# A change to a kernel

A Trainium2 kernel in raw Bass. Each change is traced through the code before it is run; then its result is given, and at the end why.

## The inputs

From the reference program:

~~~python
D_MODEL = 1024
BATCH = 1
SEQ = 256
DEPTH = 1
PLE_DIM = 256
D_POOL = 512
POOL_WINDOWS = (2, 4, 8, 16)
N_POOL_GROUPS = len(POOL_WINDOWS)
POOL_GROUP = D_POOL // N_POOL_GROUPS
D_ATTN = D_MODEL - D_POOL
N_HEADS = 8
HEAD_DIM = D_ATTN // N_HEADS
MOBA_BLOCK = 256
MOBA_TOPK = 3
Q_CHUNK = 32
NUM_BUCKETS = 32
MAX_DISTANCE = 128
D_FF = 2816
CONV_WIDTH = 3
EPS = 1e-6
D_IN = D_POOL + 3 * D_ATTN
DEPTH_2 = 2
N_MEM = 256
N_MIXERS = 3
HEAD_DIM_2 = 64
MIX_HEADS = 12
MIX_WIDTH = MIX_HEADS * HEAD_DIM_2
XA_HEADS = 4
XA_WIDTH = XA_HEADS * HEAD_DIM_2
OUT_IN = MIX_WIDTH + XA_WIDTH
ROPE_THETA = 500000.0
ROT_DIM = HEAD_DIM_2 // 4
LN_EPS = 1e-5
RMS_EPS = 1e-6
DEEPNORM_ALPHA = (2.0 * DEPTH_2) ** 0.25
DEEPNORM_BETA = (8.0 * DEPTH_2) ** -0.25
NSA_KV_HEADS = 4
NSA_GROUP = MIX_HEADS // NSA_KV_HEADS
NSA_KV_WIDTH = NSA_KV_HEADS * HEAD_DIM_2
CMP_LEN = 32
CMP_STRIDE = 16
CMP_HIDDEN = 128
SEL_BLOCK = 64
SEL_TOPK = 16
WINDOW = 512
NSA_QBLOCK = 32
MLA_Q_RANK = 256
def setup_inputs(seed=0):
    out = dict(first_inputs(seed))
    for name, value in second_inputs(seed + 1).items():
        if name != "x":
            out[name + "_2"] = value
    return out
def setup_inputs(seed=0):
    import zlib
    import numpy as np
    out = dict(_drawn_inputs(seed))
    spreads = {}
    factors = {'conv_b': 3.584,
     'nsa_cmp_pe_2': 6.227,
     'mla_q_norm_2': 8.0,
     'mla_kv_norm_2': 8.0,
     'moe_b_grp_2': 6.314,
     'moe_b_exp_2': 8.0}
    for name, (base, spread) in spreads.items():
        noise = np.random.default_rng([zlib.crc32(name.encode()), seed]).standard_normal(out[name].shape)
        drawn = base * np.exp(spread * noise) if base else spread * noise
        out[name] = __import__('jax').numpy.asarray(drawn.astype(out[name].dtype))
    for name, factor in factors.items():
        out[name] = (out[name] * factor).astype(out[name].dtype)
    return out
~~~

## The kernel

This version passes the check below. Parts that the changes do not touch are left out, as marked.

~~~python
from contextlib import ExitStack
import numpy as np
import concourse.bass as bass
from concourse import mybir
F32 = mybir.dt.float32
F32R = mybir.dt.float32r
I32 = mybir.dt.int32
ALU = mybir.AluOpType
ACT = mybir.ActivationFunctionType
AX = mybir.AxisListType
T, D = 256, 1024
KC = 8
# ... lines 13 to 16 left out
CAP = 64
NCMP = 15
# ... lines 19 to 28 left out
def constants():
    ident = np.eye(128, dtype=np.float32)
# ... lines 31 to 61 left out
C_ID, C_MASK, C_COK, C_INV, C_CNT, C_RANK, C_FLIP, C_UP, C_ONE, C_IOTA = 0, 128, 384, 414, 438, 502, 506, 634, 762, 890
# ... lines 63 to 68 left out
NHALF = 15
class Banks:
# ... lines 71 to 76 stand in the diff
            b = banks[i % len(banks)]
            self.at[stage, i] = (b, self.fills[b], self.drains[b])
            self.fills[b] += own
            self.drains[b] += 1
# ... lines 81 to 86 stand in the diff
        b, _, d = self.at[stage, i]
        return self.evac_sem[b], d
    def full(self, stage, i):
        b, f, _ = self.at[stage, i]
        return self.full_sem[b], f + 1
    def sem_full(self, stage, i):
        return self.full_sem[self.at[stage, i][0]]
    def sem_empty(self, stage, i):
        return self.evac_sem[self.at[stage, i][0]]
    def empty(self, stage, i):
        b, _, d = self.at[stage, i]
        return self.evac_sem[b], d + 1
    def all_empty(self, stage):
        last = {}
        for i in range(self.size[stage]):
            last[self.at[stage, i][0]] = self.empty(stage, i)
        return list(last.values())
# ... lines 104 to 106 left out
    def step(self, ins):
        self.n += 1
        ins.then_inc(self.sem, 1)
# ... lines 110 to 115 left out
def build(nc, ins, out, const, onehot, scratch):
    ctx = ExitStack()
    with ctx:
        def sb(name, shape, dt=F32):
            return ctx.enter_context(nc.sbuf_tensor(name, shape, dt))
# ... lines 121 to 129 left out
        s_act, s_dve = sem("s_act"), sem("s_dve")
# ... lines 131 to 141 left out
        s_kcz, s_rope, s_sgt, s_kcm, s_hid, s_kcr, s_cse, s_csx, s_pcn = (
# ... lines 143 to 149 left out
        psum = [ctx.enter_context(nc.psum_tensor(f"ps{i}", [128, 512], F32)) for i in range(8)]
        B = Banks(psum, [sem(f"s_full{i}") for i in range(8)], [sem(f"s_evac{i}") for i in range(8)])
        slots = []
# ... lines 153 to 159 left out
        with ExitStack() as same:
            hTr, yTr = (same.enter_context(nc.sbuf_tensor(n, [128, KC, T], F32R)) for n in ("hTr", "yTr"))
        hT = sb("hT", [128, KC, T])
        yT = sb("yT", [128, KC, T])
        z = sb("z", [128, 2, D])
        cst = sb("cst", [128, C_ALL])
        colv = sb("colv", [128, 112])
        gains = [sb(f"gain{i}", [128, D]) for i in range(2)]
# ... lines 168 to 176 stand in the diff
        wge = sb("wge", [128, 2, KC, 20])
        bge = sb("bge", [128, 2, 20])
        w2c = sb("w2c", [128, 2, 64])
        ident = cst[:, C_ID:C_ID + 128]
# ... lines 181 to 213 left out
        pj = ar(2 * 2600).rearrange("p (t n) -> p t n", t=2)
        qT2 = ar(6 * T).rearrange("p (c t) -> p c t", c=6)
        xqT = ar(2 * T).rearrange("p (c t) -> p c t", c=2)
        ksT = ar(5 * T).rearrange("p (c t) -> p c t", c=5)
        kwT = ar(5 * T).rearrange("p (c t) -> p c t", c=5)
        kvf = ar(4 * T)
# ... lines 220 to 232 stand in the diff
        gbcs = [z[:, 0, i * 256:i * 256 + 256] for i in range(2)]
        gT = z[:, 0, 512:768]
        tms = [z[:, 1, i * 256:i * 256 + 256] for i in range(3)]
        P4 = hT[:, :, :].rearrange("p c t -> p (c t)").rearrange("p (t e s) -> p t e s", t=2, e=16)
# ... lines 237 to 264 left out
        gmax, gs, m1, m2, rk = (sm(2) for _ in range(5))
# ... lines 266 to 271 left out
        tmp4 = [sm(96) for _ in range(4)]
        sgt = sm(72).rearrange("p (t n) -> p t n", t=2)
        hs = sm(2)
        hid = sm(120).rearrange("p (k n) -> p k n", k=2)
# ... lines 276 to 284 left out
        def cols(w, kc, n0, n):
            return (lambda a: a[:, 0:kc * n].rearrange("p (c n) -> p c n", c=kc),
                    w[:, n0:n0 + n].rearrange("(c p) n -> p c n", p=128))
        w_in, w_up, w_down, w_n = ins["w_in"][0], ins["w_up"][0], ins["w_down"][0], ins["nsa_w_in_2"][0]
        w_m, w_kv, w_o2 = ins["mla_w_in_2"][0], ins["mem_w_kv_2"], ins["w_out_2"]
        units, piece, name_of = [], [], {}
        def unit(name, parts, m=0, n=0):
            u = len(units)
            name_of[name] = u
            before = units[u - 3]["parts_so_far"] if u >= 3 else 0
            units.append(dict(parts=parts, parts_so_far=before + len(parts), pieces=(len(piece), len(piece) + n)))
            for j in range(n):
                piece.append((u, j, m))
        def by_cols(name, w, n0, n):
            unit(name, [cols(w, KC, n0, n)], 2 * n, KC // 2)
# ... lines 300 to 310 left out
        for u in range(6):
            n = min(4, NJ - 4 * u)
            unit(f"dn{u}", [(lambda a, n=n: a[:, 0:n * 1024].rearrange("p (c n) -> p c n", c=n),
                             w_down[u * 512:u * 512 + n * 128, :].rearrange("(c p) n -> p c n", p=128))], 1024, n)
        unit("ple", [(lambda a: a[:, 0:2048].rearrange("p (c n) -> p c n", c=2),
# ... lines 316 to 326 stand in the diff
        by_cols("ob0", w_o2[1], 0, 512)
        unit("uq", [(lambda a: a[:, 0:2304].rearrange("p (c n) -> p c n", c=2),
# ... lines 329 to 333 left out
        def loaded(name):
            u = name_of[name]
            return s_w[u % 3], 16 * units[u]["parts_so_far"]
        def first_piece(name):
            return units[name_of[name]]["pieces"][0]
        def used(p, c):
            return s_pc, 2 * p + 1 + c
# ... lines 341 to 357 left out
        for stage in ("rows", "rb", "pe"):
            B.work(stage, 1)
        for stage in ("q", "k", "v"):
            B.work(stage, 2, own=False)
        B.work("bt", 4)
        settled = {}
        def attention_tiles(a, jobs, pairs):
            settled[a] = list(B.drains)
# ... lines 366 to 370 left out
        for stage, n in (("memT", 4), ("mk0", 1), ("h2a", 2), ("mv0", 2), ("h2b", 2), ("mk1", 1), ("mv1", 2)):
# ... lines 372 to 374 left out
        B.plan("dn", 4, [4, 5, 6, 7], own=False)
        B.work("ple", 4)
        B.work("x2", 4)
# ... lines 378 to 389 stand in the diff
            for t in range(2):
                B.work(f"xr{i}{t}", 2)
                B.work(f"lg{i}{t}", 1)
            B.work(f"lt{i}", 1)
            B.work(f"ct{i}", 1)
            settled[f"moe{i}"] = list(B.drains)
# ... lines 396 to 399 left out
        for stage, n in (("xq2", 1), ("cq", 1), ("ck", 1)):
# ... lines 401 to 410 left out
        def pair_jobs(heads, make, p0=0):
# ... lines 412 to 427 left out
        def nsa(h, t):
            mk, w = msk(t)
            r, c, kv = 64 * (h % 2), h // 2, h // 3
# ... lines 431 to 452 left out
                j.update(J=count, q0=tiles[-1], todo=[(q, s) for q, sp in enumerate(j["S"]) for s in range(sp[2] // 128)])
                j["scale"] = [sp[4] for sp in j["S"]]
                tiles.append(tiles[-1] + len(j["S"]))
                count += 1
        Pr, Tr = [Pb[0], Pb[1], Pb[2], Lb[0]], [Tb[0], Tb[1], Tb[2], Lb[1]]
        def sync_program(e):
# ... lines 459 to 465 left out
            def load(name, wait=True):
                u = name_of[name]
                if wait and u >= 3:
                    e.wait_ge(*consumed(names[u - 3]))
                for dst, src in units[u]["parts"]:
                    e.dma_start(dst(slots[u % 3]), src).then_inc(s_w[u % 3], 16)
# ... lines 472 to 511 left out
            def expert_half(i, n):
                src = half_source(i, n)
                c = src.shape[1]
                dst = halves[n % NHALF].rearrange("p (c n) -> p c n", c=c)
                e.dma_start(dst, src).then_inc(s_wh[n % NHALF], 16)
            def expert_loads(i, held, after):
                s = s_m[i]
                for n in range(NHALF):
                    if n < 4 and n % 2 == 0:
                        e.wait_ge(*consumed(held[n // 2]))
                    elif n == 4:
                        e.wait_ge(s_pv, (48, 80)[i])
                    elif n == 9:
                        e.wait_ge(*consumed(held[2]))
                    elif n == 11:
                        e.wait_ge(s_pc, 2 * units[name_of[held[2]]]["pieces"][1])
                    expert_half(i, n)
                e.wait_ge(s_most, i + 1)
                n = e.value_load(most_i, min_val=0, max_val=T)
                with e.If(n <= CAP):
                    for n in range(NHALF, 96):
                        old = n - NHALF
                        e.wait_ge(s["wf"], 2 * (old // 4) + old % 4 // 2 + 1)
                        expert_half(i, n)
                    if after:
# ... lines 537 to 545 stand in the diff
                        if kind == "d":
                            e.wait_ge(s["dn"], 2 * p + 2)
                        else:
                            e.wait_ge(s["uf"], 8 * p + 8)
                        expert_half(i, n)
                    if after:
# ... lines 552 to 561 stand in the diff
            e.wait_ge(s_out, 32)
        def tensor_program(e):
            def claim(stage, i):
                sem_, n = B.free(stage, i)
                if n:
                    e.wait_ge(sem_, n)
                return B.ap(stage, i)
            def await_empty(*stages):
                for stage in stages:
                    for sem_, n in B.all_empty(stage):
                        e.wait_ge(sem_, n)
            def turn_row(stage, i0, t, src):
                for c in range(2):
                    bk = claim(stage, i0 + c)
                    for q in range(4):
                        kc = 4 * c + q
                        ins_ = e.transpose(bk[:, q * 128:q * 128 + 128], src[:, t, kc * 128:kc * 128 + 128], ident)
                    ins_.then_inc(B.sem_full(stage, i0 + c))
            def turn_cols(stage, src, c0, chunks, step=128):
                for c in range(0, chunks, 2):
                    bk = claim(stage, c // 2)
                    m = min(2, chunks - c)
                    for q in range(2 * m):
                        cc = c0 + (c + q // 2) * step
                        ins_ = e.transpose(bk[:, q * 128:q * 128 + 128], src[:, q % 2, cc:cc + 128], ident)
                    ins_.then_inc(B.sem_full(stage, c // 2))
            def mem_k(i):
                e.wait_ge(*loaded(f"mk{i}"))
# ... lines 590 to 596 left out
            def mem_v(i):
                e.wait_ge(*loaded(f"mv{i}"))
# ... lines 599 to 605 left out
            def three(o, l, r, first, last, group=False):
                for i, (a, b) in enumerate(((0, 0), (0, 1), (1, 0))):
                    ins_ = e.matmul(o, l[a], r[b], start=first and i == 0, stop=last and i == 2, skip_group_check=group)
                return ins_
# ... lines 610 to 624 stand in the diff
                    pc = cut(p0 + j)
                    for c in range(2):
# ... lines 627 to 635 left out
            def out_proj(stage, pair, p0):
                tok3(stage, 0, pair, 512, p0)
                bks = [claim(stage, 2 + t) for t in range(2)]
                for t in range(2):
                    for j in range(4):
                        pc = cut(p0 + 4 + j)
                        for q in range(2):
                            ins_ = three(bks[t][:, :], [a[:, 2 * j + q, t * 128:t * 128 + 128] for a in pair],
                                         [a[:, q * 512:q * 512 + 512] for a in pc], j == 0 and q == 0, j == 3 and q == 1)
                    ins_.then_inc(s_pc, 7 if t else 1)
# ... lines 646 to 653 stand in the diff
                        if u >= 2:
# ... lines 655 to 674 left out
                    if u >= 3:
                        two = jobs[2 * u - 6:2 * u - 4]
# ... lines 677 to 682 stand in the diff
                        mm = [[(j["v"][q][s], Tr[j["J"] % 4][:, o * 128:o * 128 + 128]) for o, (q, s) in enumerate(j["todo"])]
# ... lines 684 to 694 left out
            await_empty("h1")
            h1 = (hTr, yTr)
# ... lines 697 to 699 left out
            e.transpose(bk[:, 0:NROWS], rows[0:NROWS, :], ident[0:NROWS, 0:NROWS]).then_inc(B.sem_full("rows", 0))
# ... lines 701 to 704 left out
            e.transpose(bk[:, 0:32], pes[0:32, :], ident[0:32, 0:32]).then_inc(B.sem_full("pe", 0))
# ... lines 706 to 743 left out
            def down_rows(j, outs):
                pc = cut(p0 + j)
# ... lines 746 to 757 left out
            e.wait_ge(*loaded("ple"))
            await_empty("p")
# ... lines 760 to 770 left out
            await_empty("x2")
            out_proj("pg", h1, first_piece("pg0"))
            for t in range(2):
# ... lines 774 to 782 stand in the diff
                    bk = claim("kc", i)
                    m = min(2, 5 - c)
                    for q in range(2 * m):
# ... lines 786 to 814 stand in the diff
                for c in range(6):
# ... lines 816 to 823 stand in the diff
                bk = claim("pt", c)
                for q in range(4):
# ... lines 826 to 831 stand in the diff
            def experts(i):
                s = s_m[i]
                for t in range(2):
                    e.wait_ge(s_x[t], 4 + 2 * i)
                    turn_row(f"xr{i}{t}", 0, t, x)
                    await_empty(f"xr{i}{t}")
# ... lines 838 to 842 left out
                await_empty(f"lg{i}0", f"lg{i}1")
# ... lines 844 to 868 left out
            def few_tokens(i, s):
                def gather(p):
                    e.wait_ge(s["pl"], 1 if p == 0 else 2)
                    for hf in range(2):
                        for c in range(4):
                            for t in range(2):
                                kc = 4 * hf + c
# ... lines 876 to 1051 left out
        def vector_program(e):
            own, root, hi, job_tile = Own(s_dve), Tally(), Tally(), Tally()
            def settle():
                e.wait_ge(s_dve, own.n)
            def evac(stage, i, dst, src, scale=None, full=None):
                e.wait_ge(*(full or B.full(stage, i)))
                if scale is None:
                    e.tensor_copy(dst, src).then_inc(B.sem_empty(stage, i))
                else:
                    e.tensor_scalar(dst, src, scale, None, ALU.mult).then_inc(B.sem_empty(stage, i))
# ... lines 1062 to 1068 left out
            def cut(p0, p1):
                for p in range(p0, p1):
                    u, j, m = piece[p]
                    phi, plo = pieces[p % 4]
                    e.wait_ge(s_cast, p + 1)
                    e.tensor_tensor(plo[:, 0:m], slots[u % 3][:, j * m:j * m + m], phi[:, 0:m].bitcast(F32),
                                    ALU.subtract).then_inc(s_cut)
# ... lines 1076 to 1120 left out
            def rope(x1, x2, k, lo, hi_, heads, tmp, p=128):
                n = hi_ - lo
                c, s = trig[0:p, 0, k, lo:hi_], trig[0:p, 1, k, lo:hi_]
                for _ in heads:
                    c, s = c.unsqueeze(1), s.unsqueeze(1)
                c, s = c.broadcast_to([p, *heads, n]), s.broadcast_to([p, *heads, n])
                settle()
                e.tensor_tensor(tmp[0], x1, c, ALU.mult)
                e.tensor_tensor(tmp[1], x2, s, ALU.mult)
                e.tensor_tensor(tmp[2], x1, s, ALU.mult)
                own.step(e.tensor_tensor(tmp[3], x2, c, ALU.mult))
                settle()
                own.step(e.tensor_tensor(x1, tmp[0], tmp[1], ALU.subtract))
                return e.tensor_tensor(x2, tmp[2], tmp[3], ALU.add)
            def attention(a, out_dst):
                jobs = attn[a]
                n = len(jobs) // 2
                for u in range(n + 4):
                    if u < n:
                        ms = mrs[jobs[2 * u]["J"] // 2 % 2]
                        for i in (2 * u, 2 * u + 1):
# ... lines 1142 to 1148 left out
                            b, L = psum[2 * (u % 2) + j["half"]], Pr[J % 4]
# ... lines 1150 to 1156 left out
                    if 1 <= u <= n:
# ... lines 1158 to 1163 left out
                        for j in two:
                            P = Pr[j["J"] % 4]
# ... lines 1166 to 1291 left out
            e.wait_ge(*B.empty("ple", 3))
            for o in range(4):
                t, hf = o // 2, o % 2
                half = slice(hf * 512, hf * 512 + 512)
                e.wait_ge(*B.empty("pg", 2 * hf + t))
# ... lines 1297 to 1299 left out
                else:
                    own.step(ins_)
                    settle()
                    ins_ = e.tensor_tensor(x[:, t, half], x[:, t, half], sgm[:, t, half], ALU.add)
                    if hf:
# ... lines 1305 to 1337 stand in the diff
                wt = B.ap("kt", 0)[64 * q:64 * q + 64, 0:75].rearrange("p (h n) -> p h n", h=5)
                for c in range(3):
# ... lines 1340 to 1345 stand in the diff
                e.wait_ge(*B.full("cs", t))
                e.scalar_tensor_tensor(p3, B.ap("cs", t)[:, 0:180].rearrange("p (h n) -> p h n", h=12), -1.0,
                                       cbias[:, t, :].unsqueeze(1).broadcast_to([128, 12, NCMP]), ALU.mult,
                                       ALU.add).then_inc(B.sem_empty("cs", t))
                e.wait_ge(*B.empty("cs", t))
                if t:
                    e.wait_ge(s_csx, 1)
                own.step(e.tensor_reduce(cms[:, 0, :], p3, AX.X, ALU.max))
# ... lines 1354 to 1359 stand in the diff
                if t:
                    e.wait_ge(s_pcn, 1)
                own.step(e.tensor_tensor(p3, p3, cok[:, t, :].unsqueeze(1).broadcast_to([128, 12, NCMP]), ALU.mult))
# ... lines 1363 to 1369 left out
                e.wait_ge(s_sgt, 1)
                own.step(e.tensor_tensor(cms[:, 3, :], cms[:, 2, :], sgt[:, t, :].rearrange("p (h b) -> p h b", b=3)[:, :, 0],
                                         ALU.mult))
                settle()
                e.tensor_tensor(p3, p3, cms[:, 3, :].unsqueeze(2).broadcast_to([128, 12, NCMP]), ALU.mult).then_inc(s_pcn)
# ... lines 1375 to 1388 stand in the diff
                settle()
                own.step(e.tensor_tensor(c4, src, mx.unsqueeze(2).broadcast_to([128, 2, 4]), ALU.is_equal))
# ... lines 1391 to 1396 left out
            def experts(i):
# ... lines 1398 to 1401 left out
                e.wait_ge(*B.full(f"lt{i}", 0))
                e.wait_ge(s_small, 16 * 11)
                b = B.ap(f"lt{i}", 0)
                e.tensor_tensor(lg, b[:, 0:40].rearrange("p (t n) -> p t n", t=2),
                                bge[:, i, :].unsqueeze(1).broadcast_to([128, 2, 20]), ALU.add).then_inc(B.sem_empty(f"lt{i}", 0))
                e.wait_ge(*B.empty(f"lt{i}", 0))
# ... lines 1408 to 1460 left out
            def few_tokens(i, s):
                def places(e0, e1):
                    n = e1 - e0
                    for t in range(2):
                        io = cst[:, C_IOTA:C_IOTA + CAP].unsqueeze(1).broadcast_to([128, n, CAP])
                        pt = pos[:, t * 16 + e0:t * 16 + e1].unsqueeze(2).broadcast_to([128, n, CAP])
# ... lines 1467 to 1530 left out
            def project(n):
# ... lines 1532 to 1535 left out
                if part == 2:
                    e.wait_ge(*B.full("mt0", 1))
                evac(f"mp{n}", 1, qk[:, 1, :, :], B.ap(f"mp{n}", 1)[:, 0:384].rearrange("p (h d) -> p h d", h=4))
                for t in range(2):
                    e.wait_ge(*B.empty(f"mp{n}", t))
# ... lines 1541 to 1543 left out
            def turned_heads(n):
                part, kind = n // 2, n % 2
                dst, h0 = (qT3, kT3)[kind], 4 * part + 2
# ... lines 1547 to 1550 left out
                if n >= 2:
                    turned_heads(n - 2)
# ... lines 1553 to 1559 stand in the diff
            def settle():
                e.wait_ge(s_act, own.n)
            def evac(stage, i, dst, src, scale=None, full=None):
                e.wait_ge(*(full or B.full(stage, i)))
                if scale is None:
                    e.copy(dst, src).then_inc(B.sem_empty(stage, i))
                else:
                    e.mul(dst, src, scale).then_inc(B.sem_empty(stage, i))
            def high(stage, i, dst, src, scale=None, full=None):
                e.wait_ge(*(full or B.full(stage, i)))
                if scale is None:
                    e.copy(dst, src).then_inc(s_hi)
                else:
                    e.mul(dst, src, scale).then_inc(s_hi)
# ... lines 1574 to 1577 left out
            def cast(p0, p1):
                for p in range(p0, p1):
                    u, j, m = piece[p]
                    if j == 0:
                        e.wait_ge(s_w[u % 3], 16 * units[u]["parts_so_far"])
                    if p >= 4:
                        e.wait_ge(s_pc, 2 * (p - 4) + 2)
                    e.copy(pieces[p % 4][0][:, 0:m], slots[u % 3][:, j * m:j * m + m]).then_inc(s_cast)
# ... lines 1586 to 1594 left out
            def attention(a, out_dst):
                jobs = attn[a]
                n = len(jobs) // 2
                for u in range(n + 4):
                    if u < n:
                        ms = mrs[jobs[2 * u]["J"] // 2 % 2]
                        for i in (2 * u, 2 * u + 1):
                            j = jobs[i]
                            J, nq = j["J"], len(j["S"])
                            P = Pr[J % 4]
# ... lines 1605 to 1665 left out
            for u in range(NJ // 2):
# ... lines 1667 to 1679 left out
                for j in (2 * u, 2 * u + 1):
                    e.wait_ge(*B.empty("up", j))
                    e.copy(h2h[:, j, :], gbs[j % 3]).then_inc(s_h2h)
# ... lines 1683 to 1696 left out
            for i in range(4):
                t, hf = i % 2, i // 2
                e.wait_ge(*(used(p0 + 3, t) if hf == 0 else (s_pc, 2 * p0 + (16 if t else 9))))
                e.activation(sgm[:, t, hf * 512:hf * 512 + 512], B.ap("pg", i)[:, :],
                             ACT.Sigmoid).then_inc(B.sem_empty("pg", i))
# ... lines 1702 to 1712 stand in the diff
                    i = 3 * kv + c // 2
                    m, lo = min(2, 5 - c), 1 if c == 0 else 0
                    e.wait_ge(*B.full("kc", i))
                    wt = B.ap("kc", i)[:, 0:m * 256].rearrange("p (c t) -> p c t", c=m)
                    ins_ = e.copy(X[0:64, c + lo - 1:c + m - 1, :], wt[0:64, lo:m, :])
# ... lines 1718 to 1748 stand in the diff
                    evac(f"xr{i}0", c, hT[:, 4 * c:4 * c + 4, 0:128],
# ... lines 1750 to 1839 left out
            def turned_heads(n):
                part, kind = n // 2, n % 2
                dst, h0 = (qT3, kT3)[kind], 4 * part
# ... lines 1843 to 1854 left out
        def pool_program(e):
# ... lines 1856 to 1882 left out
            for g in range(4):
                src = uT[:, g, :]
                for k in range(g + 1):
                    sh = 1 << k
                    dst = (pA, pB)[k % 2]
# ... lines 1888 to 1913 left out
            def add_shift(gain_loads, n):
                e.wait_ge(s_zg, n)
                e.wait_ge(s_g[1], 16 * gain_loads)
# ... lines 1917 to 1920 left out
            for hf in range(2):
                half = slice(hf * 512, hf * 512 + 512)
                e.wait_ge(s_gm, hf + 1)
# ... lines 1924 to 1931 stand in the diff
                e.drain()
                e.memset(X[:, 4, :], 0.0)
                e.drain()
                e.tensor_copy(X[:, 4, 0:32:2], peT[:, kv * 16:kv * 16 + 16]).then_inc(s_kcz)
                e.drain()
                e.memset(X[64:128, 0:4, T - 1:T], 0.0).then_inc(s_kcz)
            e.drain()
            e.memset(kcB, 0.0).then_inc(s_kcz)
            for a in (0, 320):
                e.drain()
                e.memset(kcp[:, a:a + 64], 0.0).then_inc(s_kcz)
            e.drain()
            e.memset(hs, 0.0).then_inc(s_kcz)
# ... lines 1945 to 2044 left out
~~~

## The check

Each version is built for the chip and then run in the instruction-level simulator with its race detector on. The run must end, and the outputs must be finite and agree with the reference within bounds. A version can fail by a data race, a semaphore race, a deadlock, NaN or inf, wrong values, a read of memory that it has not written, or a refusal by the build. The simulator fills memory that was never written with NaN and refuses most reads of bytes that still belong to an earlier tile. The race detector takes semaphore waits and drains, with what follows from them, as order. Queue order serves between TensorE's matmuls and transposes, except in the row-tile case below; on another engine it does not order a compute instruction's write after an earlier compute instruction's read, whatever the distance. It also counts as data races, when nothing orders them, two engines on one PSUM bank and 32-partition quadrant, reads included; two matmuls from different row tiles of one tiling mode into one bank and quadrant; and two Pool instructions in which different Q7 cores both read or both write the same 16 partitions, the cores being counted from each operand's start partition. A wait on an engine's compute instruction covers its earlier compute instructions. Most reads of SBUF or PSUM bytes last written under another tensor's name are refused, padding included.

## Change 1, to the kernel above

~~~diff
--- before.py
+++ after.py
@@ -71,6 +71,7 @@
     def __init__(self, psum, full, evac):
         self.psum, self.full_sem, self.evac_sem = psum, full, evac
         self.fills, self.drains, self.at, self.turn, self.size = [0] * 8, [0] * 8, {}, 0, {}
+        self.turn_side = 0
     def plan(self, stage, n, banks, own=True):
         self.size[stage] = n
         for i in range(n):
@@ -81,6 +82,9 @@
     def work(self, stage, n, own=True):
         self.plan(stage, n, [(self.turn + i) % 4 for i in range(4)], own)
         self.turn = (self.turn + n) % 4
+    def side(self, stage, n):
+        self.plan(stage, n, [4 + (self.turn_side + i) % 4 for i in range(4)])
+        self.turn_side = (self.turn_side + n) % 4
     def ap(self, stage, i):
         return self.psum[self.at[stage, i][0]]
     def free(self, stage, i):
@@ -168,9 +172,9 @@
         with ExitStack() as same:
             h2h, h2l = (same.enter_context(nc.sbuf_tensor(n, [128, NJ, T], F32R)) for n in ("h2h", "h2l"))
         arena = sb("arena", [128, 12360])
-        Lb = [sb(f"L{i}", [128, 512]) for i in range(2)]
-        Pb = [sb(f"P{i}", [128, 512]) for i in range(3)]
-        Tb = [sb(f"PT{i}", [128, 512]) for i in range(3)]
+        ring = sb("ring", [128, 4096])
+        Pb, Tb = ([ring[:, b + i * 512:b + i * 512 + 512] for i in range(3)] for b in (0, 2048))
+        Lb = [ring[:, b:b + 512] for b in (1536, 3584)]
         small = sb("small", [128, 1600])
         mkT = sb("mkT", [128, 2, 2, T])
         mv = sb("mv", [128, 2, 2, T])
@@ -220,13 +224,13 @@
         kcp = ar(384)
         kcm = [kcp[:, 64:320].rearrange("p (h d) -> p h d", h=4), ar(256).rearrange("p (h d) -> p h d", h=4)]
         pc3 = [ar(180).rearrange("p (h n) -> p h n", h=12) for _ in range(2)]
-        kvX = [a[:, 0:5, :] for a in (hT, yT)]
+        kvX = [ring[:, i * 1280:i * 1280 + 1280].rearrange("p (c t) -> p c t", c=5) for i in range(2)]
         PcT = [z[:, h // 4, (h % 4) * T:(h % 4) * T + T] if h < 8 else kvf[:, (h - 8) * T:(h - 7) * T] for h in range(12)]
         PcT2 = [z[:, c // 2, (c % 2) * 512:(c % 2) * 512 + 512].rearrange("p (h t) -> p h t", h=2) if c < 4
                 else kvf[:, (c - 4) * 512:(c - 3) * 512].rearrange("p (h t) -> p h t", h=2) for c in range(6)]
         xgs = [arena[:, i * 1024:i * 1024 + 1024] for i in range(2)]
         yes = [yT[:, 4 * i:4 * i + 4, :].rearrange("p c t -> p (c t)") for i in range(2)]
-        halves = [slots[i][:, h * 2048:h * 2048 + 2048] for i in (1, 0) for h in range(2)]
+        halves = [slots[i][:, h * 2048:h * 2048 + 2048] for i in range(2) for h in range(2)]
         halves += [arena[:, 2048 + i * 2048:4096 + i * 2048] for i in range(5)]
         halves += [slots[i][:, h * 2048:h * 2048 + 2048] for i in (2, 3, 4) for h in range(2)]
         bts = [b[:, h:h + 256] for b in (Pb[2], Tb[0], Tb[1], Tb[2]) for h in (0, 256)]
@@ -316,11 +320,14 @@
                       ins["w_ple"][0].rearrange("(c p) n -> p c n", p=128))])
         for c in range(2):
             by_cols(f"pg{c}", ins["w_ple_gate"][0], c * 512, 512)
-        for c in range(6):
-            by_cols(f"n{c}", w_n, c * 512, 512 if c < 5 else 36)
-        by_cols("oa0", w_o2[0], 0, 512)
+        for c in (1, 2, 0):
+            by_cols(f"n{c}", w_n, c * 512, 512)
         unit("cmp", [(lambda a, kv=kv: a[:, kv * 2048:kv * 2048 + 2048].rearrange("p (c h) -> p c h", c=16),
                       ins["nsa_cmp_w1_2"][0, kv].rearrange("(c p) h -> p c h", p=128)) for kv in range(2)])
+        for c in (4, 3):
+            by_cols(f"n{c}", w_n, c * 512, 512)
+        unit("n5", [cols(w_n, KC, 2560, 36)], KC * 36, 1)
+        by_cols("oa0", w_o2[0], 0, 512)
         by_cols("oa1", w_o2[0], 512, 512)
         by_cols("m0", w_m, 0, 512)
         by_cols("m1", w_m, 512, 160)
@@ -378,12 +385,9 @@
         B.work("pg", 4, own=False)
         B.work("x3", 4)
         B.work("n", 12, own=False)
-        B.work("kc", 6)
-        for kv in range(2):
-            B.work(f"ch{kv}", 1)
-            B.work(f"cc{kv}", 1)
-        for stage, n in (("qt", 3), ("kt", 1), ("cs", 2), ("ks", 3), ("kw", 3), ("xq", 1), ("pt", 6)):
-            B.work(stage, n)
+        for stage, n in (("kc", 6), ("ks", 3), ("ch0", 1), ("ch1", 1), ("qt", 3), ("cc0", 1), ("cc1", 1), ("kt", 1), ("cs", 2),
+                         ("kw", 3), ("xq", 1), ("pt", 6)):
+            B.side(stage, n)
         attention_tiles(1, 32, 8)
         B.work("oa", 4, own=False)
         def moe_tiles(i):
@@ -537,9 +541,9 @@
                         e.wait_ge(s["wf"], 43)
                         load(after[2], False)
                         e.wait_ge(s["wf"], 46)
+                        load(after[0], False)
+                        e.wait_ge(s["wf"], 47)
                         load(after[1], False)
-                        e.wait_ge(s["wf"], 47)
-                        load(after[0], False)
                 with e.Else():
                     for n in range(NHALF, 96):
                         kind, p = BLOCKS[(n - NHALF) // 4]
@@ -552,10 +556,10 @@
                         e.wait_ge(s["dn"], 16)
                         for name in after:
                             load(name, False)
-            expert_loads(0, ("cmp", "oa0", "oa1"), ("m0", "m1", "ob0"))
+            expert_loads(0, ("n5", "oa0", "oa1"), ("m0", "m1", "ob0"))
             for name in ("uq", "ukv", "ob1"):
                 load(name)
-            expert_loads(1, ("ukv", "uq", "ob1"), ())
+            expert_loads(1, ("uq", "ukv", "ob1"), ())
             for t in range(2):
                 e.wait_ge(s_x[t], 7)
                 e.dma_start(out[0, t * 128:t * 128 + 128, :], x[:, t, :]).then_inc(s_out, 16)
@@ -610,15 +614,19 @@
             def cut(p):
                 e.wait_ge(s_cut, p + 1)
                 return [a[:, 0:piece[p][2]] for a in pieces[p % 4]]
-            def tok3(stage, i0, pair, n, p0):
-                bks = [claim(stage, i0 + t) for t in range(2)]
-                for j in range(4):
+            def tok3_steps(bks, pair, n, p0, steps, each=2):
+                for j in steps:
                     pc = cut(p0 + j)
                     for t in range(2):
-                        for q in range(2):
-                            ins_ = three(bks[t][:, 0:n], [a[:, 2 * j + q, t * 128:t * 128 + 128] for a in pair],
-                                         [a[:, q * n:q * n + n] for a in pc], j == 0 and q == 0, j == 3 and q == 1)
+                        for q in range(each):
+                            c = each * j + q
+                            ins_ = three(bks[t][:, 0:n], [a[:, c, t * 128:t * 128 + 128] for a in pair],
+                                         [a[:, q * n:q * n + n] for a in pc], c == 0, c == KC - 1)
                         ins_.then_inc(s_pc)
+            def two_banks(stage, i0):
+                return [claim(stage, i0 + t) for t in range(2)]
+            def tok3(stage, i0, pair, n, p0):
+                tok3_steps(two_banks(stage, i0), pair, n, p0, range(4))
             def feat3(stage, i0, pair, n, chunk, p0):
                 bks = [claim(stage, i0 + c) for c in range(2)]
                 for j in range(4):
@@ -646,8 +654,8 @@
             def attention(a):
                 jobs = attn[a]
                 n = len(jobs) // 2
-                for b, d in enumerate(settled[a]):
-                    e.wait_ge(B.evac_sem[b], d)
+                for b in range(4):
+                    e.wait_ge(B.evac_sem[b], settled[a][b])
                 for u in range(n + 3):
                     if u < n:
                         two = jobs[2 * u:2 * u + 2]
@@ -677,6 +685,8 @@
                         t = two[0]["t"]
                         if t == 0:
                             claim(f"o{a}", two[0]["pair"])
+                        if a == 1 and u == 3:
+                            await_empty("pt")
                         ob = B.ap(f"o{a}", two[0]["pair"])
                         for i in (2 * u - 6, 2 * u - 5):
                             e.wait_ge(*B.empty(f"t{a}", i))
@@ -774,9 +784,11 @@
                 e.wait_ge(s_x[t], 3)
                 turn_row("x3", 2 * t, t, x)
             await_empty("x3")
-            for c in range(6):
-                tok3("n", 2 * c, h1, 512 if c < 5 else 36, first_piece(f"n{c}"))
-            await_empty("n")
+            tok3("n", 0, h1, 512, first_piece("n1"))
+            tok3("n", 2, h1, 512, first_piece("n2"))
+            tok3("n", 4, h1, 512, first_piece("n0"))
+            for i in range(4):
+                e.wait_ge(*B.empty("n", i))
             for kv in range(2):
                 for c in range(0, 5, 2):
                     i = 3 * kv + c // 2
@@ -786,29 +798,42 @@
                         c0 = 704 + kv * 256 + (c + q // 2) * 64
                         ins_ = e.transpose(bk[:, q * 128:q * 128 + 128], pj[:, q % 2, c0:c0 + 128], ident)
                     ins_.then_inc(B.sem_full("kc", i))
-            e.wait_ge(*loaded("cmp"))
-            e.wait_ge(s_kcz, 8)
-            await_empty("kc")
-            for kv in range(2):
+            e.wait_ge(s_rope, 2)
+            turn_cols("ks", pj, 1280 - 64, 5, 64)
+            def hidden(kv):
                 wv = slot_of("cmp")[:, kv * 2048:kv * 2048 + 2048].rearrange("p (c h) -> p c h", c=16)
                 bk = claim(f"ch{kv}", 0)
                 for c in range(16):
                     ins_ = e.matmul(bk[:, 0:75].rearrange("p (h n) -> p h n", h=5), wv[:, c, :],
                                     kvX[kv][:, :, 2 * c:2 * c + 225:16], start=(c == 0), stop=(c == 15))
                 ins_.then_inc(B.sem_full(f"ch{kv}", 0))
+            def compressed(kv):
                 e.wait_ge(*B.empty(f"ch{kv}", 0))
                 bk = claim(f"cc{kv}", 0)
                 for h in range(4):
                     ins_ = e.matmul(bk[0:NCMP, h * 64:h * 64 + 64], hid[:, kv, h * 15:h * 15 + 15], w2c[:, kv, :],
                                     start=True, stop=True)
                 ins_.then_inc(B.sem_full(f"cc{kv}", 0))
-            e.wait_ge(s_rope, 2)
+            bks, p0 = two_banks("n", 6), first_piece("n4")
+            tok3_steps(bks, h1, 512, p0, range(3))
+            e.wait_ge(*loaded("cmp"))
+            e.wait_ge(s_kcz, 8)
+            await_empty("kc")
+            hidden(0)
+            tok3_steps(bks, h1, 512, p0, range(3, 4))
+            hidden(1)
+            e.wait_ge(s_rope, 4)
             turn_cols("qt", pj, 0, 6)
+            compressed(0)
+            compressed(1)
+            bks, p0 = two_banks("n", 8), first_piece("n3")
+            tok3_steps(bks, h1, 512, p0, range(2))
             bk = claim("kt", 0)
             e.wait_ge(s_kcr, 1)
             for h in range(5):
                 ins_ = e.transpose(bk[:, h * 15:h * 15 + 15], kcp[0:NCMP, h * 64:h * 64 + 128], ident[0:NCMP, 0:NCMP])
             ins_.then_inc(B.sem_full("kt", 0))
+            tok3_steps(bks, h1, 512, p0, range(2, 4))
             await_empty("qt", "kt")
             for t in range(2):
                 bk = claim("cs", t)
@@ -816,8 +841,11 @@
                     ins_ = e.matmul(bk[:, c * 30:c * 30 + 30], qT2[:, c, t * 128:t * 128 + 128],
                                     kcB[:, c // 3, c % 3, :, :].rearrange("p q n -> p (q n)"), start=True, stop=True)
                 ins_.then_inc(B.sem_full("cs", t))
-            turn_cols("ks", pj, 1280 - 64, 5, 64)
+            tok3_steps(two_banks("n", 10), h1, 36, first_piece("n5"), range(1), KC)
+            e.wait_ge(s_rope, 6)
             turn_cols("kw", pj, 1792 - 64, 5, 64)
+            for i in range(10, 12):
+                e.wait_ge(*B.empty("n", i))
             turn_cols("xq", pj, 2340, 2)
             e.wait_ge(s_pcn, 2)
             for c in range(6):
@@ -826,6 +854,7 @@
                     h, t = 2 * c + q // 2, q % 2
                     ins_ = e.transpose(bk[0:NCMP, q * 128:q * 128 + 128], pc3[t][:, h, :], ident)
                 ins_.then_inc(B.sem_full("pt", c))
+            await_empty("ks", "kw", "xq", "cc1")
             attention(1)
             await_empty("o1")
             out_proj("oa", (yTr, hTr), first_piece("oa0"))
@@ -1305,33 +1334,42 @@
                         ins_.then_inc(s_x[1])
             for t in range(2):
                 turned_low("x3", 2 * t, t, (hTr, yTr))
-            for c in range(6):
-                p0 = first_piece(f"n{c}")
-                cut(p0 + 4, p0 + 8)
-                n = 512 if c < 5 else 36
-                evac("n", 2 * c + 1, pj[:, 1, c * 512:c * 512 + n], B.ap("n", 2 * c + 1)[:, 0:n], None, used(p0 + 3, 1))
-            for sem_, n in B.all_empty("n"):
-                e.wait_ge(sem_, n)
-            e.wait_ge(*B.full("kc", 5))
+            def second_row(i, c, n, last):
+                evac("n", i, pj[:, 1, c * 512:c * 512 + n], B.ap("n", i)[:, 0:n], None, used(last, 1))
+            def rope_heads(t, b0, heads):
+                hh = pj[:, t, b0:b0 + heads * 64].rearrange("p (h d) -> p h d", h=heads)
+                tq = [a[:, 0:8 * heads].rearrange("p (h d) -> p h d", h=heads) for a in tmp4]
+                rope(hh[:, :, 0:8], hh[:, :, 8:16], t, 0, 8, [heads], tq).then_inc(s_rope)
+            p0 = first_piece("n1")
+            cut(p0 + 4, p0 + 8)
+            second_row(1, 1, 512, p0 + 3)
+            p0 = first_piece("n2")
+            cut(p0 + 4, p0 + 8)
+            second_row(3, 2, 512, p0 + 3)
+            p0 = first_piece("n0")
+            cut(p0 + 4, p0 + 6)
             e.wait_ge(s_trig, 1)
             for t in range(2):
-                h12 = pj[:, t, 0:768].rearrange("p (h d) -> p h d", h=12)
-                tq = [a.rearrange("p (h d) -> p h d", h=12) for a in tmp4]
-                own.step(rope(h12[:, :, 0:8], h12[:, :, 8:16], t, 0, 8, [12], tq))
-                for b0 in (1280, 1792):
-                    h4 = pj[:, t, b0:b0 + 256].rearrange("p (h d) -> p h d", h=4)
-                    tk = [a[:, 0:32].rearrange("p (h d) -> p h d", h=4) for a in tmp4]
-                    ins_ = rope(h4[:, :, 0:8], h4[:, :, 8:16], t, 0, 8, [4], tk)
-                    if b0 == 1280:
-                        own.step(ins_)
-                    else:
-                        ins_.then_inc(s_rope)
-                        e.wait_ge(s_rope, t + 1)
+                e.wait_ge(*B.empty("n", 2 + t))
+                rope_heads(t, 1280, 4)
+                e.wait_ge(s_rope, 1 + t)
+            cut(p0 + 6, p0 + 8)
+            second_row(5, 0, 512, p0 + 3)
+            p0 = first_piece("n4")
+            cut(p0 + 4, p0 + 5)
+            for t in range(2):
+                e.wait_ge(*B.empty("n", t))
+                e.wait_ge(*B.empty("n", 4 + t))
+                rope_heads(t, 0, 12)
+                e.wait_ge(s_rope, 3 + t)
+            cut(p0 + 5, p0 + 8)
+            second_row(7, 4, 512, p0 + 3)
             evac("qt", 1, qT2[:, 2:4, :], B.ap("qt", 1)[:, :].rearrange("p (c t) -> p c t", c=2), -0.125)
-            for kv in range(2):
-                e.wait_ge(*B.empty(f"cc{kv}", 0))
+            e.wait_ge(*B.empty("cc0", 0))
             tk = [a[0:NCMP, 0:32].rearrange("p (h d) -> p h d", h=4) for a in tmp4]
             rope(kcm[0][0:NCMP, :, 0:8], kcm[0][0:NCMP, :, 8:16], 2, 0, 8, [4], tk, NCMP).then_inc(s_kcr)
+            p0 = first_piece("n3")
+            cut(p0 + 4, p0 + 5)
             e.wait_ge(*B.full("kt", 0))
             e.wait_ge(s_kcz, 8)
             for q in range(2):
@@ -1340,6 +1378,13 @@
                     h = (2 * c + q) // 3 + 1 - q
                     ins_ = e.tensor_copy(kcB[64 * q:64 * q + 64, :, c, q, :], wt[:, h:h + 3:2, :])
             ins_.then_inc(B.sem_empty("kt", 0))
+            cut(p0 + 5, p0 + 7)
+            second_row(9, 3, 512, p0 + 3)
+            e.wait_ge(s_kcr, 1)
+            for t in range(2):
+                e.wait_ge(*B.empty("n", 8 + t))
+                rope_heads(t, 1792, 4)
+                e.wait_ge(s_rope, 5 + t)
             settle()
             for t in range(2):
                 p3 = pc3[t]
@@ -1354,6 +1399,7 @@
                 settle()
                 e.tensor_tensor(p3, p3, cms[:, 0, :].unsqueeze(2).broadcast_to([128, 12, NCMP]),
                                 ALU.subtract).then_inc(s_csx)
+            second_row(11, 5, 36, first_piece("n5"))
             for t in range(2):
                 p3 = pc3[t]
                 e.wait_ge(s_cse, t + 1)
@@ -1375,14 +1421,14 @@
             for c in (1, 3, 5):
                 evac("pt", c, PcT2[c][0:NCMP, :, :], B.ap("pt", c)[0:NCMP, :].rearrange("p (h t) -> p h t", h=2))
             attention(1, 0)
-            def mixed(stage, unit0, gain_loads, p0):
-                cut(p0 + 4, p0 + 8)
+            def mixed(stage, gain_loads, p0, ahead):
+                cut(p0 + ahead, p0 + 8)
                 for t in range(2):
                     add_stats(stage, t, t, 0, used(p0 + 3, t))
                 for t in range(2):
                     add_stats(stage, 2 + t, t, 1, (s_pc, 2 * p0 + (16 if t else 9)))
                     layer_norm(t, gain_loads)
-            mixed("oa", "oa0", 3, first_piece("oa0"))
+            mixed("oa", 3, first_piece("oa0"), 2)
             def first_max(dst, src, mx):
                 settle()
                 own.step(e.tensor_reduce(mx, src, AX.X, ALU.max))
@@ -1553,7 +1599,7 @@
             turned_heads(4)
             turned_heads(5)
             attention(2, 0)
-            mixed("ob", "ob0", 5, first_piece("ob0"))
+            mixed("ob", 5, first_piece("ob0"), 4)
             experts(1)
         def scalar_program(e):
             own, squares = Own(s_act), Tally()
@@ -1702,11 +1748,22 @@
             cast(p0 + 8, p0 + 12)
             for t in range(2):
                 turned_high("x3", 2 * t, t, hTr)
-            for c in range(6):
+            def first_row(i, c, n, last):
+                evac("n", i, pj[:, 0, c * 512:c * 512 + n], B.ap("n", i)[:, 0:n], None, used(last, 0))
+            def keys(stage, dst):
+                for c in (0, 2, 4):
+                    m = min(2, 5 - c)
+                    evac(stage, c // 2, dst[:, c:c + m, :], B.ap(stage, c // 2)[:, 0:m * 256].rearrange("p (c t) -> p c t", c=m))
+            def hidden(kv):
+                e.wait_ge(*B.full(f"ch{kv}", 0))
+                b = B.ap(f"ch{kv}", 0)
+                own.step(e.copy(hs[:, kv:kv + 1], b[:, 60:61]))
+                settle()
+                e.activation(hid[:, kv, :], b[:, 0:60], ACT.Silu, bias=hs[:, kv:kv + 1]).then_inc(B.sem_empty(f"ch{kv}", 0))
+            for i, c in ((0, 1), (2, 2), (4, 0)):
                 p0 = first_piece(f"n{c}")
                 cast(p0 + 4, p0 + 8)
-                n = 512 if c < 5 else 36
-                evac("n", 2 * c, pj[:, 0, c * 512:c * 512 + n], B.ap("n", 2 * c)[:, 0:n], None, used(p0 + 3, 0))
+                first_row(i, c, 512, p0 + 3)
             for kv in range(2):
                 X = kvX[kv]
                 for c in range(0, 5, 2):
@@ -1718,31 +1775,35 @@
                     if c < 4:
                         ins_ = e.copy(X[64:128, c:c + 2, 0:T - 1], wt[64:128, :, 1:T])
                     ins_.then_inc(B.sem_empty("kc", i))
-            for sem_, n in B.all_empty("n"):
-                e.wait_ge(sem_, n)
-            e.activation(sgt, pj[:, :, 2304:2340], ACT.Sigmoid).then_inc(s_sgt)
-            for kv in range(2):
-                e.wait_ge(*B.full(f"ch{kv}", 0))
-                b = B.ap(f"ch{kv}", 0)
-                own.step(e.copy(hs[:, kv:kv + 1], b[:, 60:61]))
-                settle()
-                e.activation(hid[:, kv, :], b[:, 0:60], ACT.Silu, bias=hs[:, kv:kv + 1]).then_inc(B.sem_empty(f"ch{kv}", 0))
-                evac(f"cc{kv}", 0, kcm[kv][0:NCMP, :, :], B.ap(f"cc{kv}", 0)[0:NCMP, 0:256].rearrange("p (h d) -> p h d", h=4))
+            p0 = first_piece("n4")
+            cast(p0 + 4, p0 + 6)
+            keys("ks", ksT)
+            cast(p0 + 6, p0 + 7)
+            hidden(0)
+            cast(p0 + 7, p0 + 8)
+            first_row(6, 4, 512, p0 + 3)
+            hidden(1)
             for i in (0, 2):
                 evac("qt", i, qT2[:, 2 * i:2 * i + 2, :], B.ap("qt", i)[:, :].rearrange("p (c t) -> p c t", c=2), -0.125)
+            for kv in range(2):
+                evac(f"cc{kv}", 0, kcm[kv][0:NCMP, :, :], B.ap(f"cc{kv}", 0)[0:NCMP, 0:256].rearrange("p (h d) -> p h d", h=4))
+            for i in (6, 7):
+                e.wait_ge(*B.empty("n", i))
+            e.activation(sgt, pj[:, :, 2304:2340], ACT.Sigmoid).then_inc(s_sgt)
+            p0 = first_piece("n3")
+            cast(p0 + 4, p0 + 7)
+            first_row(8, 3, 512, p0 + 3)
             for t in range(2):
                 e.wait_ge(s_csx, t + 1)
                 e.activation(pc3[t], pc3[t], ACT.Exp).then_inc(s_cse)
-            for stage, dst in (("ks", ksT), ("kw", kwT)):
-                for c in (0, 2, 4):
-                    m = min(2, 5 - c)
-                    evac(stage, c // 2, dst[:, c:c + m, :], B.ap(stage, c // 2)[:, 0:m * 256].rearrange("p (c t) -> p c t", c=m))
+            first_row(10, 5, 36, first_piece("n5"))
+            keys("kw", kwT)
             evac("xq", 0, xqT, B.ap("xq", 0)[:, :].rearrange("p (c t) -> p c t", c=2), -0.125)
             for c in (0, 2, 4):
                 evac("pt", c, PcT2[c][0:NCMP, :, :], B.ap("pt", c)[0:NCMP, :].rearrange("p (h t) -> p h t", h=2))
             attention(1, 0)
             p0 = first_piece("oa0")
-            cast(p0 + 4, p0 + 8)
+            cast(p0 + 2, p0 + 8)
             def experts(i):
                 s = s_m[i]
                 for c in range(2):
@@ -1924,8 +1985,6 @@
                 e.drain()
                 ins_ = e.tensor_tensor(x[:, 0, half], x[:, 0, half], sgm[:, 0, half], ALU.add)
             ins_.then_inc(s_x[0])
-            for sem_, n in B.all_empty("n"):
-                e.wait_ge(sem_, n)
             e.wait_ge(*B.empty("pe", 0))
             for kv in range(2):
                 X = kvX[kv]
~~~

### Trace

1. The hunks in order.
- `Banks.side`: rotation over banks 4-7.
- `ring` [128, 4096] replaces the separate P, PT and L tensors; `kvX` moves from `hT`/`yT` into `ring`.
- `halves`: slot order 0, 1 instead of 1, 0.
- Units: n1, n2, n0, cmp, n4, n3, n5 (one piece), oa0, oa1.
- Stages kc, ks, ch, qt, cc, kt, cs, kw, xq, pt move to side banks; `n` stays on banks 0-3.
- Sync: two expert load orders and held names.
- Tensor: `tok3_steps`; `attention` waits on banks 0-3 only, with later waits for the side stages; projections interleave with transposes.
- Vector: `rope_heads`, per-stage `s_rope` counts 1..6; the all-`n` wait and `e.wait_ge(*B.full("kc", 5))` go.
- Scalar: reordered casts and evacuations.
- Pool: the all-`n` wait before the `X` memsets goes.

2. Ring sizes: Pb at 0, 512, 1024; Lb[0] at 1536; Tb at 2048, 2560, 3072; Lb[1] at 3584, ending at 4096. This is the same 8 x 512 floats as before, so space does not grow. kvX takes 0..1280 and 1280..2560, inside the ring. Everything is under one tensor name, so reuse needs order rather than a new owner. Lines of Pool that could show its last wait on attention 0 are partly left out; the printed `e.wait_ge(s_gm, hf + 1)` precedes the memsets, and its producer is not printed.

3. Pieces. `n5` has m = 288 and KC*36 = 288, and `tok3_steps(..., range(1), KC)` runs c = 0..7, start at 0 and stop at 7. After n3, p0+4 is n5's piece and p0+5, p0+6 are oa0's first two. Scalar casts `p0 + 4, p0 + 7`, then oa0 continues at `p0 + 2`; Vector cuts the same ranges, ending with `mixed("oa", 3, ..., 2)`. The counts close.

4. Is there a cycle? Casting n0's p0+4..p0+7 (n4's pieces) needs `s_pc` through n0 and n4's load. Tensor then does kc, waits `s_rope, 2`, does ks, and starts n4. Vector gets to rope 2 after `cut(p0 + 4, p0 + 6)`, which those casts supply. Rope 4 needs n 0, 1, 4, 5 drained and `cut(p0 + 4, p0 + 5)` of n4, whose cast needs n4's piece 0, issued before Tensor waits for rope 4. For n3, `cut(p0 + 5, p0 + 7)` needs pieces 1 and 2; Tensor issues piece 1 before kt and piece 2 after it, and Vector has already evacuated kt. No cycle appears.

5. Projection columns. Sigmoid reads `pj[:, :, 2304:2340]`, inside n4 (2048..2560), and waits for n 6 and 7. xq reads 2340..2596, from n4 and n5; Tensor waits for n 10 and 11. Since n tiles step over four banks, 10 shares a bank with 6 and 11 with 7, so the larger counts cover n4. That closes.

6. kc transposes read `c0 = 704 + kv * 256 + (c + q // 2) * 64` to c0+128. For kv = 0, c = 0, t = 0 this is 704..832. A middle trip, kv = 0, c = 4, is 960..1088. The last trip, kv = 1, c = 4, has c0 = 1216 and reads 1216..1344 for each t. Units n1 and n2 (512..1536) cover all of it, and Tensor waits for n 0..3. Writers before the reads are present.

7. Who writes those bytes next? `rope_heads(t, 1280, 4)` writes columns 1280..1296 of the first head, through `x1` and `x2`. That is inside 1216..1344. Is the rope held until kc 5 has been read? Formerly `e.wait_ge(*B.full("kc", 5))` stood before the ropes; it is removed. Vector now runs `cut(p0 + 4, p0 + 6)` of n0, `s_trig`, and `B.empty("n", 2 + t)`.

8. Transitive order from kc to the rope. The cut's last wait is `s_cast` at piece p0+5; its cast waits `s_pc` for `2 * (p - 4) + 2`, that is piece p0+1 of n0. Tensor issues kc after n0's piece p0+3. The casts also precede Scalar's kc evacuation. `B.empty("n", 2 + t)` is the drain of n2's banks. None of these is after a kc transpose.

9. The opposite order, rope before kc. Tensor waits before kc for n 0..3, all drained before the rope (n 3 by `second_row(3, ...)`). kc 5 claims bank 5, whose previous tile kc 1 is drained by Scalar after `first_row(4, 0, ...)`, which waits `used(p0+3, 0)`; none of that depends on the rope. `e.wait_ge(s_rope, 2)` stands after the kc loop. So neither direction is ordered: Tensor reads and Vector writes the same SBUF bytes. The Trainium skill's big-picture page calls unsynced concurrent access to the same memory a real hazard, as engines run independently.

10. Does it affect values? For c = 4 the evacuation takes only `wt[0:64, ...]`, so columns 1280..1344 are transposed into partitions that are not copied. Numbers could stay right, but the operand still reads those bytes, and the check counts the race.

11. The q rope, columns 0..768, also meets kc's 704..768. It is preceded by `cut(p0 + 4, p0 + 5)` of n4, whose cast Scalar issues after waiting for `B.full("kc", i)` of all six. That one is ordered, unlike step 7.

12. ks with c = 4 reads 1472..1600, and 1536..1600 belong to n3, projected later. Whether earlier arena use wrote those bytes lies in left-out lines; the upper half seems to be padding. It follows kc in any case, as does the rest of the side-bank schedule.

13. Ranking: the unordered pair in steps 7 to 9 is certain on every schedule, and comes first on the queues. The stale or unwritten ks padding is only possible. The forecast is a data race on `pj` columns 1280..1296 between the last kc transposes and the first key rope.

Verdict before the run: it fails with a data race (chance of passing: 10 in 100).

### Result

The version failed with a data race.

~~~text
RaceCondition: Single-core race (core 0)
READ(arena) without proper synchronization with prior op WRITE(arena) which is DVE instruction #350, but this READ is only synchronized with DVE instructions through #343.
Prior Instruction I-10396 : DVE TensorTensor wait:S[s_dve]>=50 out=[dt.float32@arena_set+1280:[[12360, 128], [64, 4], [1, 8]]] in=[dt.float32@small_set+644:[[1600, 128], [1, 32]], dt.float32@small_set+740:[[1600, 128], [1, 32]]] op=AluOpType.subtract  update:S[s_dve]++1
Current Instruction I-3503 :  PE Matmult wait:S[s_evac5]>=10 out=[dt.float32@ps5_set:[[512, 128], [1, 128]]] in=[dt.float32@cst_set:[[1018, 128], [1, 128]], dt.float32@arena_set+1216:[[12360, 128], [1, 128]]] start_tensor_calc=True stop_tensor_calc=True is_transpose=True tile_size=(128, 128) tile_position=(0, 0) 
~~~

## Trying a fix

Steps 7 to 9 found it. DVE #350 is the key rope's write at arena_set+1280, wait `s_dve` 50; the PE transpose reads 128 columns from arena_set+1216 into ps5, the kc 5 tile, ordered only through #343. Vector needs the removed `B.full("kc", 5)` wait before its first rope.

~~~diff
--- before.py
+++ after.py
@@ -1349,4 +1349,5 @@
             p0 = first_piece("n0")
             cut(p0 + 4, p0 + 6)
+            e.wait_ge(*B.full("kc", 5))
             e.wait_ge(s_trig, 1)
             for t in range(2):
~~~

The wait covers all kc transposes, so both the key ropes and the q ropes follow them. It adds no cycle: kc needs n 0..3 drained and Scalar's evacuations, whose n0 pieces are already cut. Later increments on bank 5's full semaphore come from TensorE in order after the counted one. The risk is a hidden second fault: the ks read of columns 1536..1600 before n3, or Pool's earlier memsets over memory whose last use is left out. Chance of passing: 72 in 100.

The patched version passed the check.

The run confirms that the restored wait removes the race and leads to no deadlock; the patched version was not run on a chip. It cures the fault: only `kc` 5 reads past column 1280, so no weaker wait on a `kc` tile would do. It gives up any overlap of those transposes with the key ropes. The forecast's doubts about the `ks` read and Pool's memsets rested on left-out lines.

## Why change 1 failed

The deciding rule is the check's: semaphore waits give order between engines, and here neither direction had any. Before the change Vector held `e.wait_ge(*B.full("kc", 5))` ahead of the ropes, which put every `kc` read before them.

On a chip the racing columns land in partitions 64 to 127 of that tile, and the evacuation for `c` = 4 copies only `wt[0:64, lo:m, :]`; by the code only the checker objects (chip not run).

The trace in hindsight. Steps 7 to 9 decided it and hold: the removed wait, the overlap of 1216..1344 with 1280..1296, and the absence of order both ways. Step 10's point about discarded columns bears on the values only; the patched version still reads them, now before the rope.

Step 2 on Pool's last wait and step 12 on who first wrote 1536..1600 rested on left-out lines. The patched version still has the `ks` read of 1472..1600, and its pass settles that doubt and step 4's search for a cycle for the simulator only.

To carry over. When a change removes a cross-engine wait, compare the full range of every access before it, including columns whose results are dropped, with the accesses that the wait had held back. Where two overlap and at least one writes, look for another chain of waits that still orders them, as step 11 does for the q rope.
